# A change to a kernel

A Trainium2 kernel in raw Bass. Each change is traced through the code before it is run; then its result is given, and at the end why.

## The inputs

From the reference program:

~~~python
D_MODEL = 1024
BATCH = 1
SEQ = 2048
DEPTH = 1
HEAD_DIM = 64
MIX_WIDTH = D_MODEL
A_WIDTH = MIX_WIDTH // 4
A_HEADS = A_WIDTH // HEAD_DIM
CHUNK = 128
B_WIDTH = MIX_WIDTH // 2
B_HEADS = B_WIDTH // HEAD_DIM
B_KV_HEADS = B_HEADS // 4
KV_WIDTH = B_KV_HEADS * HEAD_DIM
WINDOW = 128
BLOCK = WINDOW
N_BUCKETS = 32
MAX_DISTANCE = 128
C_WIDTH = MIX_WIDTH - A_WIDTH - B_WIDTH
CONV_WIDTH = 31
IN_WIDTH = 2 * A_WIDTH + B_WIDTH + 2 * KV_WIDTH + 2 * C_WIDTH
N_EXPERTS = 32
N_GROUPS = 4
EXPERTS_PER_GROUP = N_EXPERTS // N_GROUPS
TOP_K = 2
D_EXPERT = D_MODEL // 2
MOE_BLOCK = 128
ALPHA = (2 * DEPTH) ** 0.25
BETA = (8 * DEPTH) ** -0.25
LN_EPS = 1e-5
ADA_SCALE = 0.2
NEG_INF = -1e30
kernel_name = 'hybrid_gmlp_swa_conformer_grouped_moe_encoder'
_drawn_inputs = setup_inputs
def setup_inputs(seed: int = 0) -> dict:
    key = jax.random.key(seed)
    ks = iter(jax.random.split(key, 40))
    def nrm(shape, s=1.0):
        return s * jax.random.normal(next(ks), shape, jnp.float32)
    L = DEPTH
    return {
        'x': nrm((BATCH, SEQ, D_MODEL)),
        'c': nrm((BATCH, D_MODEL)),
        'ada_w': nrm((L, D_MODEL, 6 * D_MODEL), ADA_SCALE * D_MODEL ** -0.5),
        'ada_b': nrm((L, 6 * D_MODEL), 0.02),
        'w_in': nrm((L, D_MODEL, IN_WIDTH), D_MODEL ** -0.5),
        'b_in': nrm((L, IN_WIDTH), 0.02),
        'gmlp_ln_g': 1.0 + nrm((L, A_WIDTH), 0.02),
        'gmlp_ln_b': nrm((L, A_WIDTH), 0.02),
        'gmlp_ws': nrm((L, A_HEADS, CHUNK, CHUNK), CHUNK ** -0.5),
        'gmlp_bs': 1.0 + nrm((L, A_HEADS, CHUNK), 0.02),
        'attn_sink': nrm((L, B_HEADS), 0.5),
        'conv_w': nrm((L, CONV_WIDTH, C_WIDTH), CONV_WIDTH ** -0.5),
        'conv_b': nrm((L, C_WIDTH), 0.02),
        'conv_ln_g': 1.0 + nrm((L, C_WIDTH), 0.02),
        'conv_ln_b': nrm((L, C_WIDTH), 0.02),
        'w_out': nrm((L, MIX_WIDTH, D_MODEL), BETA * MIX_WIDTH ** -0.5),
        'b_out': nrm((L, D_MODEL), 0.02),
        'ln_mix_g': 1.0 + nrm((L, D_MODEL), 0.02),
        'ln_mix_b': nrm((L, D_MODEL), 0.02),
        'w_gate': nrm((L, N_EXPERTS, D_MODEL, D_EXPERT), D_MODEL ** -0.5),
        'w_up': nrm((L, N_EXPERTS, D_MODEL, D_EXPERT), D_MODEL ** -0.5),
        'w_down': nrm((L, N_EXPERTS, D_EXPERT, D_MODEL), BETA * D_EXPERT ** -0.5),
        'ln_ffn_g': 1.0 + nrm((L, D_MODEL), 0.02),
        'ln_ffn_b': nrm((L, D_MODEL), 0.02),
        'rel_bias': nrm((N_BUCKETS, B_HEADS), 0.5),
        'router_w': nrm((D_MODEL, N_EXPERTS), D_MODEL ** -0.5),
        'router_bias': nrm((N_EXPERTS,), 0.01),
    }
def setup_inputs(seed=0):
    import zlib
    import numpy as np
    out = dict(_drawn_inputs(seed))
    spreads = {}
    factors = {'gmlp_ln_g': 3.631,
     'gmlp_ln_b': 4.599,
     'gmlp_bs': 3.406,
     'attn_sink': 8.0,
     'conv_ln_g': 3.731,
     'conv_ln_b': 6.593,
     'ln_ffn_g': 2.827,
     'ln_ffn_b': 2.91}
    for name, (base, spread) in spreads.items():
        noise = np.random.default_rng([zlib.crc32(name.encode()), seed]).standard_normal(out[name].shape)
        drawn = base * np.exp(spread * noise) if base else spread * noise
        out[name] = __import__('jax').numpy.asarray(drawn.astype(out[name].dtype))
    for name, factor in factors.items():
        out[name] = (out[name] * factor).astype(out[name].dtype)
    return out
~~~

## The kernel

This version passes the check below. Parts that the changes do not touch are left out, as marked.

~~~python
import math
from contextlib import ExitStack
import numpy as np
import concourse.bass as bass
from concourse import mybir
ALU = mybir.AluOpType
ACT = mybir.ActivationFunctionType
AX = mybir.AxisListType
F32 = mybir.dt.float32
F32R = mybir.dt.float32r
I32 = mybir.dt.int32
P = 128
D = 1024
SEQ = 2048
TILES = SEQ // P
DC = D // P
HD = 64
A_W, A_HEADS = 256, 4
B_W, B_HEADS, KV_HEADS = 512, 8, 2
C_W, TAPS = 256, 31
HALO = TAPS // 2
CC = C_W // P
# ... lines 23 to 28 left out
BAND = 3 * P
N_BUCKETS, MAX_DISTANCE = 32, 128
E, GROUPS, EPG = 32, 4, 8
DE = D // 2
EC = DE // P
ALPHA = 2 ** 0.25
LN_EPS = 1e-5
NEG = -1e30
HALF = 512
# ... lines 38 to 41 left out
BLOCKS_MIN, BLOCKS_MAX = 2 * SEQ // ROWS, 2 * SEQ // ROWS + E
PIECE = 2
TABLE_ROWS = 2
WORD, N_ALL = range(TABLE_ROWS)
WORD_MAX = 16 * E - 1
LIST_COLS = E * SLOTS
PAD_TILES = 2
RING = 4
NJ = BLOCKS_MAX + 2 * RING
# ... lines 51 to 56 left out
CONST = {}
# ... lines 58 to 132 left out
GATE, VALUE, SGU_V, SGU_U, KEY, VAL, QUERY = range(7)
# ... lines 134 to 137 left out
PER_HALF = 4 * CHUNK_PAIRS
UNITS = 2 * PER_HALF
MACROS = SEQ // HALF
QPAIRS = B_HEADS // 2
EDGE = 32
SPAN = SEQ // 2
# ... lines 144 to 150 stand in the diff
WO_AT = 17
WO_ROWS = DC + 1
# ... lines 153 to 158 left out
def units_up_to(n, kinds):
    return sum(kind_of(i) in kinds for i in range(n + 1))
EMPTIED_BY_ACT = (GATE, SGU_V, SGU_U, VAL)
# ... lines 162 to 168 stand in the diff
        def sem(name):
            keep["done_semaphores"].append(nc.alloc_semaphore(name=name))
            return keep["done_semaphores"][-1]
        const = keep["const"]
        C = {k: const[:, a:b] for k, (a, b) in CONST.items()}
        ident = C["identity"]
        k_all, v_all, carry = keep["k_all"], keep["v_all"], keep["carry"]
        x_raw = keep["x_raw"]
        x_hi = [sb(f"x_hi_{m}", [P, DC, HALF], F32R) for m in range(2)]
        x_lo = [sb(f"x_lo_{m}", [P, DC, HALF], F32R) for m in range(2)]
# ... lines 179 to 210 stand in the diff
        ada_ring = [q_stage[:, :, :, :].rearrange("p a b c -> p (a b c)"),
                    cat_stage[:, :, :, :].rearrange("p a b c -> p (a b c)"),
# ... lines 213 to 218 left out
        banks = [ctx.enter_context(nc.psum_tensor(f"proj_bank{b}", [P, HALF], F32)) for b in range(8)]
# ... lines 220 to 226 left out
        late_used, rows_read, rows_ready, rows_stored = (
            sem("late_used"), sem("rows_read"), sem("rows_ready"), sem("rows_stored"))
        toe_filled, toe_ready, toe_stored, toe_spread = (
            sem("toe_filled"), sem("toe_ready"), sem("toe_stored"), sem("toe_spread"))
        gain_landed, wo_scaled, wo_high, wo_low, wo_hi_stored = (
            sem("gain_landed"), sem("wo_scaled"), sem("wo_high"), sem("wo_low"), sem("wo_hi_stored"))
        wo_landed = [sem(f"wo_raw_landed_{i}") for i in range(2)]
        wo_lo_stored = [sem(f"wo_lo_stored_{i}") for i in range(2)]
# ... lines 235 to 239 left out
        filled, act_emptied, dve_emptied, kq_high = (
            sem("proj_filled"), sem("act_emptied"), sem("dve_emptied"), sem("kq_high"))
        q_stored = [sem(f"q_stored_{i}") for i in range(2)]
        vT_filled, v_eps_ready, v_rstd_ready, v_norm_ready = (
            sem("vT_filled"), sem("v_eps_ready"), sem("v_rstd_ready"), sem("v_norm_ready"))
        mix_filled, mix_emptied, ya_ready = sem("mix_filled"), sem("mix_emptied"), sem("ya_ready")
        val_filled, val_emptied = sem("val_filled"), sem("val_emptied")
        conv_steps, dve_steps = sem("conv_steps"), sem("dve_steps")
        mean_filled, cen_ready, sq_ready, var_filled, std_ready, norm_ready, silu_ready = (
            sem("mean_filled"), sem("cen_ready"), sem("sq_ready"), sem("var_filled"), sem("std_ready"),
            sem("norm_ready"), sem("yc_silu_ready"))
        cat_high, cat_low = sem("cat_high"), sem("cat_low")
        cat_stored = [sem(f"cat_stored_{i}") for i in range(2)]
        q_bias_ready = sem("q_bias_ready")
        late_cat = [cat_stage[:, 0], cat_stage[:, 1], gelu_v, gelu_u, tmp, sig]
        late_cat_high, late_cat_low, yc_stored = sem("late_cat_high"), sem("late_cat_low"), sem("yc_stored")
        def windows_before(h, w):
            return sum(len(LN_WINDOWS[i]) for i in range(h)) + w
# ... lines 258 to 262 left out
        N_STAGED = ya_index(3, 1) + 1
# ... lines 264 to 267 left out
        def y_source(h, c, tap):
            first = EDGE + CONV_FIRST[h] - SPAN * h - HALO + tap
            return y_win[:, c, first:first + CONV_COUNT[h]]
# ... lines 271 to 277 stand in the diff
            sp.dma_start(const[:, :], io["const"]).then_inc(consts_landed, 16)
            sp.dma_start(ada_b[:, :], io["ada_b"]).then_inc(consts_landed, 16)
            sp.dma_start(relb[:, :], io["relb"]).then_inc(consts_landed, 16)
# ... lines 281 to 311 left out
            def store_yc(h, w):
                a, n = LN_WINDOWS[h][w]
# ... lines 314 to 325 stand in the diff
                sp.wait_ge(dve_emptied, units_up_to(n, EMPTIED_BY_DVE))
# ... lines 327 to 339 left out
            for n in range(UNITS):
# ... lines 341 to 369 left out
                if h == 1 and r == 1:
# ... lines 371 to 376 stand in the diff
                        "p (h n) -> p h n", h=B_HEADS),
                        bass.AP(io["toe"], 0, [[4 * P - 1, P], [4 * P * P, B_HEADS], [1, BAND]])
                        ).then_inc(keep["band_landed"], 16)
                    for t in range(2):
                        for slot in range(2):
# ... lines 382 to 396 stand in the diff
            pe.wait_ge(consts_landed, 16 * 5)
            mm(banks[4][0:B_HEADS, :], relb[:, :], onehot, start=True, stop=True).then_inc(toe_filled, 1)
# ... lines 399 to 474 left out
            def conv_mean(h):
                pe.wait_ge(conv_steps, CC * TAPS * (h + 1))
                if h == 0:
# ... lines 478 to 489 stand in the diff
                for w in range(len(LN_WINDOWS[h])):
# ... lines 491 to 497 stand in the diff
                project(n)
# ... lines 499 to 508 left out
                if r == 18:
# ... lines 510 to 519 stand in the diff
                                 nc.vector.tensor_copy)
# ... lines 521 to 632 left out
            def centre(h):
                for w in range(len(LN_WINDOWS[h])):
# ... lines 635 to 641 stand in the diff
                    n, at = LN_WINDOWS[h][w][1], windows_before(h, w)
                    cols = conv_cols(h, w)
                    dve.wait_ge(std_ready, at + 1)
                    nc.vector.reciprocal(std[:, cols], std[:, cols]).then_inc(dve_steps, steps.one())
                    after()
                    tt(conv[:, :, cols], conv[:, :, cols], std[:, cols].unsqueeze(1).to_broadcast([P, CC, n]),
                       ALU.mult).then_inc(norm_ready, 1)
            def split_late_yc(w):
                n = LN_WINDOWS[1][w][1]
                for c in range(CC):
                    dve.wait_ge(late_cat_high, CC * w + c + 1)
                    stage = late_cat[CC * w + c]
                    low(stage[:, 1, 0:n].bitcast(F32R), conv[:, c, conv_cols(1, w)], stage[:, 0, 0:n]
                        ).then_inc(late_cat_low, 1)
# ... lines 656 to 663 left out
            for h in range(2):
                taps = convolve(h)
                for r in range(PER_HALF):
# ... lines 667 to 675 stand in the diff
                        if h == 1 and p == 0 and m == 0:
                            dve.wait_ge(var_filled, len(LN_WINDOWS[0]))
                            copy(y_win[:, :, 0:EDGE], y_win[:, :, SPAN:SPAN + EDGE]).then_inc(dve_steps, steps.one())
# ... lines 679 to 731 left out
                    if r == 13:
# ... lines 733 to 749 stand in the diff
            act.dma_start(b_in[:, :], io["b_in"]).then_inc(params_landed, 16)
            act.dma_start(g_ws[:, :, :], io["g_ws"]).then_inc(params_landed, 16)
            act.dma_start(g_bs[:, :, :], io["g_bs"]).then_inc(params_landed, 16)
# ... lines 753 to 801 left out
            def square(h):
                for w in range(len(LN_WINDOWS[h])):
                    act.wait_ge(cen_ready, windows_before(h, w) + 1)
                    af(y_win[:, :, conv_cols(h, w)], conv[:, :, conv_cols(h, w)], ACT.Square).then_inc(sq_ready, 1)
# ... lines 806 to 812 stand in the diff
                    cols, n = conv_cols(h, w), LN_WINDOWS[h][w][1]
                    at = windows_before(h, w)
# ... lines 815 to 825 left out
            def late_silu(w):
                cols, n, at = conv_cols(1, w), LN_WINDOWS[1][w][1], windows_before(1, w)
                act.wait_ge(norm_ready, at + 1)
                for c in range(CC):
                    last = af(conv[:, c, cols], conv[:, c, cols], ACT.Silu, bias=cw[:, c, TAPS + 2:TAPS + 3],
                              scale=cw[:, c, TAPS + 1:TAPS + 2])
                last.then_inc(silu_ready, 1)
                if w == 0:
                    for slot in range(2):
                        act.wait_ge(cat_stored[slot], 16 * N_STAGED)
                else:
                    act.wait_ge(vT_filled, MACROS)
                    act.wait_ge(cat_low, N_STAGED)
                    act.wait_ge(dve_emptied, units_up_to(PER_HALF + 7, EMPTIED_BY_DVE))
                act.wait_ge(silu_ready, at + 1)
                for c in range(CC):
                    nc.scalar.copy(late_cat[CC * w + c][:, 0, 0:n].bitcast(F32R), conv[:, c, cols]
                                   ).then_inc(late_cat_high, 1)
# ... lines 844 to 854 stand in the diff
                    if n >= 4:
                        act.wait_ge(dve_emptied, units_up_to(n - 3 if p == 1 else n - PER_HALF + 5, EMPTIED_BY_DVE))
# ... lines 857 to 913 left out
                if r == 18:
# ... lines 915 to 926 stand in the diff
            for macro in range(MACROS):
# ... lines 928 to 930 left out
                if macro == 1:
# ... lines 932 to 941 left out
                    for k in range(WO_ROWS):
                        if k + 1 < WO_ROWS:
                            load_wo(k + 1)
# ... lines 945 to 954 stand in the diff
        def sem(name):
            return ctx.enter_context(nc.semaphore(name))
        const = keep["const"]
        C = {k: const[:, a:b] for k, (a, b) in CONST.items()}
        ident = C["identity"]
        k_all, v_all, carry = keep["k_all"], keep["v_all"], keep["carry"]
# ... lines 961 to 985 stand in the diff
# ... lines 986 to 990 left out
# ... lines 991 to 997 stand in the diff
        spent = probs[:, :, :].rearrange("p a b -> p (a b)")
# ... lines 999 to 1009 left out
        S = [ctx.enter_context(nc.psum_tensor(f"psum_scores{g}", [P, HALF], F32)) for g in range(2)]
# ... lines 1011 to 1015 left out
        band_landed, rows_landed, router_landed = keep["band_landed"], sem("rows_landed"), sem("router_landed")
        wo_landed = [sem(f"wo_kept_landed_{k}") for k in range(DC)]
        bias_landed, x_biased = sem("bias_landed"), sem("x_biased")
# ... lines 1019 to 1038 left out
        spare_steps, spare_cleared = sem("spare_steps"), sem("spare_cleared")
# ... lines 1040 to 1042 left out
        half_h2_ready = sem("last_half_h2_ready")
# ... lines 1044 to 1049 stand in the diff
            return (s - lag) // 2 if 0 <= s - lag < TILES and (s - lag) % 2 == 0 else None
        STEPS = TILES + 7
        def blocks_of_tile(t):
            return range(max(t - 1, 0), min(t + 2, TILES))
# ... lines 1054 to 1060 stand in the diff
                if t >= 2:
                    sp.wait_ge(scores_filled, B_HEADS * (t - 1))
# ... lines 1063 to 1075 left out
            def load_first(e, tile, weights, landed, pieces):
# ... lines 1077 to 1079 left out
                for piece in range(pieces):
                    if e > 0:
# ... lines 1082 to 1106 stand in the diff
                    if t == LAST - 1:
                        load_first(0, experts["gate_up_now"], "w_gate_up", "gate_up_landed", DC // PIECE)
                    sp.wait_ge(h2_ready, t + 1)
                    sp.dma_start(io["h2"][t], h2[:, :]).then_inc(h2_stored, 16)
                    sp.wait_ge(x1_ready, t + 1)
                    sp.dma_start(io["x1"][t], x1[:, :]).then_inc(x1_stored, 16)
            load_first(0, experts["down_now"], "w_down", "down_landed", EC // PIECE)
            sp.wait_ge(h2_ready, TILES)
            sp.dma_start(io["h2"][LAST], last_h2).then_inc(h2_stored, 16)
            sp.wait_ge(wo_filled, 2 * TILES)
# ... lines 1117 to 1123 left out
        def _(pe):
            mm, tr = nc.tensor.matmul, nc.tensor.transpose
# ... lines 1126 to 1136 left out
            def scores(t, i):
                n = P * len(blocks_of_tile(t))
# ... lines 1139 to 1144 stand in the diff
                    for g in range(KV_HEADS):
# ... lines 1146 to 1173 left out
                            last.then_inc(wo_filled, 1)
# ... lines 1175 to 1180 stand in the diff
                for c, b in list(enumerate(blocks_of_tile(t)))[chunks.start:chunks.stop]:
# ... lines 1182 to 1229 left out
            for s in range(STEPS):
                z, attn, out, route_of = (tile_at(s, lag) for lag in (0, 1, 2, 3))
                for i in range(QPAIRS):
                    if attn is not None:
                        transpose_probs(attn, i)
                    if z is not None:
# ... lines 1236 to 1241 stand in the diff
                    weigh(attn, range(0, 2))
# ... lines 1243 to 1273 left out
        def _(dve):
# ... lines 1275 to 1306 left out
            def add_bias(t):
# ... lines 1308 to 1314 stand in the diff
                dve.wait_ge(x_biased, t + 1)
# ... lines 1316 to 1339 left out
            def modulate(t):
# ... lines 1341 to 1346 left out
                tt(h2[:, :], h2[:, :], h2_shift[:, :], ALU.add).then_inc(h2_ready, 1)
            def keep_x1(t):
# ... lines 1349 to 1355 stand in the diff
                tt(x1[:, :], x1[:, :], x1_shift[:, :], ALU.add).then_inc(x1_ready, 1)
# ... lines 1357 to 1551 left out
            for s in range(TILES + 1):
# ... lines 1553 to 1556 left out
                for i in range(QPAIRS):
# ... lines 1558 to 1567 left out
                    if i in (0, 3):
# ... lines 1569 to 1574 stand in the diff
                if attn is not None:
# ... lines 1576 to 1581 stand in the diff
                    dve.wait_ge(setup_steps, 3)
                    tt(h2_shift[:, :], h2_shift[:, :], h2[:, :], ALU.add).then_inc(setup_steps, 1)
# ... lines 1584 to 1606 left out
        def _(act):
# ... lines 1608 to 1633 left out
            for s in range(STEPS):
# ... lines 1635 to 1640 left out
                if z is not None:
                    act.wait_ge(sink_arg_ready, z + 1)
                    act.wait_ge(exp_ready, B_HEADS * (z + 1))
                    af(sink_exp[:, :], sink_arg[:, :], ACT.Exp).then_inc(sink_exp_ready, 1)
# ... lines 1645 to 1650 stand in the diff
# ... lines 1651 to 1658 left out
                if attn is not None:
# ... lines 1660 to 1671 stand in the diff
                    af(xn[:, :], r[:, :], ACT.Identity, bias=r_stat[:, 16:17], scale=r_stat[:, 15:16]
                       ).then_inc(xn_ready, 1)
                if route_of is not None:
                    act.wait_ge(logits_filled, route_of + 1)
                    if route_of >= 4:
# ... lines 1677 to 1696 stand in the diff
# ... lines 1697 to 1711 left out
            for s in range(STEPS):
# ... lines 1713 to 1721 left out
                if (u := pair_at(s, 7)) is not None:
# ... lines 1723 to 1729 left out
                    for i in range(2):
                        for choice in range(2):
# ... lines 1732 to 1737 stand in the diff
        def sb(name, shape, dt=F32):
            return ctx.enter_context(nc.sbuf_tensor(name, shape, dt))
# ... lines 1740 to 1749 left out
        def sb(name, shape, dt=F32):
            return ctx.enter_context(nc.sbuf_tensor(name, shape, dt))
# ... lines 1752 to 1754 left out
        C = {k: const[:, a:b] for k, (a, b) in CONST.items()}
# ... lines 1756 to 1767 left out
        list_column, table = C["list_column"].bitcast(I32), keep["table"]
# ... lines 1769 to 1803 left out
        def blocks(engine, but=0):
# ... lines 1805 to 1815 left out
        block = ctx.enter_context(nc.Block())
# ... lines 1817 to 2006 left out
            def square(t):
                act.wait_ge(mean_ready, t + 1)
                if t > 0:
                    act.wait_ge(squares_ready, t)
                af(down_raw[:, 0, 3, :], late(t), ACT.Square, bias=minus_mean[:, t:t + 1],
                   accum_out=squares[:, t:t + 1]).then_inc(squares_ready, 1)
# ... lines 2013 to 2128 left out
            def centre(t):
                dve.wait_ge(squares_ready, t + 1)
                stt(late(t), late(t), minus_mean[:, t:t + 1], out_gain, ALU.add, ALU.mult
                    ).then_inc(centred, 1)
# ... lines 2133 to 2142 left out
def build(nc, io):
    with ExitStack() as ctx:
# ... lines 2145 to 2151 stand in the diff
        keep["expert_width"] = EXPERT_WIDTH
        keep["gate_up_landed"] = [ctx.enter_context(nc.semaphore(f"gate_up_landed_{piece}"))
                                  for piece in range(DC // PIECE)]
        keep["down_landed"] = [ctx.enter_context(nc.semaphore(f"down_landed_{piece}"))
                               for piece in range(EC // PIECE)]
        keep["ids_scattered"] = [ctx.enter_context(nc.semaphore(f"ids_scattered_{i}")) for i in range(2)]
        with ExitStack() as mixing:
            keep["k_all"] = mixing.enter_context(nc.sbuf_tensor("k_all", [P, 2, SEQ], F32R))
            keep["v_all"] = mixing.enter_context(nc.sbuf_tensor("v_all", [P, TILES, KV_W], F32))
            keep["x_raw"] = mixing.enter_context(nc.sbuf_tensor("x_raw", [P, DC, HALF], F32))
# ... lines 2162 to 2169 stand in the diff
    from concourse.bass_utils import run_bass_kernel_spmd
# ... lines 2171 to 2194 left out
    conv = np.concatenate([a["conv_w"][0], a["conv_b"], a["conv_ln_g"], a["conv_ln_b"]], 0)
# ... lines 2196 to 2228 left out
    io = {k: nc.dram_tensor(f"in_{k}", v.shape, mybir.dt.from_np(v.dtype), kind="ExternalInput").ap()
          for k, v in arrays.items()}
    io["out"] = nc.dram_tensor("out", (TILES, P, D), F32, kind="ExternalOutput").ap()
    io["toe"] = nc.dram_tensor("toe_rows", (B_HEADS, P, 4 * P), F32, kind="Internal")
    io["x1"] = nc.dram_tensor("x1_kept", (TILES + PAD_TILES, P, D), F32, kind="Internal").ap()
    io["h2"] = nc.dram_tensor("h2_kept", (TILES + PAD_TILES, P, D), F32, kind="Internal").ap()
    io["toe_row"] = nc.dram_tensor("toe_row_kept", (B_HEADS, 4 * P), F32, kind="Internal").ap()
    io["wo"] = nc.dram_tensor("w_out_kept", (WO_ROWS, P, 2, D), F32, kind="Internal").ap()
    io["mods"] = nc.dram_tensor("mod_rows_kept", (4, D), F32, kind="Internal").ap()
    io["q"] = nc.dram_tensor("q_kept", (TILES, P, QPAIRS, 2, P), F32, kind="Internal").ap()
    io["ya"] = nc.dram_tensor("ya_kept", (TILES, P, 2, 2, P), F32, kind="Internal").ap()
    io["yc"] = nc.dram_tensor("yc_kept", (P, CC, 2, SEQ), F32, kind="Internal").ap()
# ... lines 2241 to 2250 left out
~~~

## The check

Each version is built for the chip and then run in the instruction-level simulator with its race detector on. The run must end, and the outputs must be finite and agree with the reference within bounds. A version can fail by a data race, a semaphore race, a deadlock, NaN or inf, wrong values, a read of memory that it has not written, or a refusal by the build. The simulator fills memory that was never written with NaN and refuses most reads of bytes that still belong to an earlier tile.

## Change 1, to the kernel above

~~~diff
--- before.py
+++ after.py
@@ -144,7 +144,7 @@
 CONV_FIRST = (0, SPAN - EDGE // 2)
 CONV_COUNT = (SPAN - EDGE // 2, SPAN + EDGE // 2)
 LN_WINDOWS = (((0, 512), (512, 496)), ((0, 352), (352, 344), (696, 344)))
-LN_BANKS = (7, 4, 5)
+LN_BANKS = ((7, 4), (7, 3, 6))
 TAPS_AT = {4: 3, 5: 3, 6: 3, 7: 3, 8: 4, 9: 4, 10: 2, 11: 3, 12: 1, 13: 2, 14: 3, 15: 2, 16: 4, 17: 4, 18: 3, 19: 4,
            20: 3, 21: 4, 22: 4, 23: 3}
 ADA_AT = 2
@@ -162,7 +162,7 @@
 EMPTIED_BY_DVE = (VALUE, KEY, QUERY)
 QUERY_CHUNKS = slice(2 * 5, 2 * 7)
 MINUS_SCALE = -HD ** -0.5
-def project_tokens(nc, io, keep):
+def project_tokens(nc, io, keep, block):
     with ExitStack() as ctx:
         def sb(name, shape, dt=F32):
             return ctx.enter_context(nc.sbuf_tensor(name, shape, dt))
@@ -179,32 +179,32 @@
         w_raw = [sb(f"w_raw_{i}", [P, DC, P]) for i in range(2)]
         w_hi = [sb(f"w_hi_{i}", [P, DC, P], F32R) for i in range(2)]
         w_lo = [sb(f"w_lo_{i}", [P, DC, P], F32R) for i in range(2)]
-        sig = sb("sig", [P, 2, HALF])
-        y_win = sb("y_win", [P, CC, EDGE + SPAN + EDGE // 2])
-        conv = sb("conv", [P, CC, SPAN + EDGE // 2])
-        gelu_v, gelu_u = sb("gelu_v", [P, 2, HALF]), sb("gelu_u", [P, 2, HALF])
         v_nat = sb("v_nat", [P, 4, A_W])
         val_T = sb("val_T", [P, HALF])
-        q_stage = sb("q_stage", [P, 2, 2, HALF])
-        cat_stage = sb("cat_stage", [P, 2, 2, HALF])
-        tmp = sb("sgu_tmp", [P, 2, HALF])
-        std = sb("conv_std", [P, SPAN + EDGE // 2])
+        ada_b_rows = sb("ada_b_rows", [P, 2, HALF])
+        mod_rows = ada_b_rows
+        g_ws = sb("g_ws", [P, A_HEADS, P])
+        g_bs = sb("g_bs_rows", [P, A_HEADS, P])
+        g_shift = sb("g_shift", [P, A_W])
+        g_bias = sb("g_bias", [P, 2, P])
+        g_gain = sb("g_gain", [P, 2])
         v_stat = sb("v_stat", [P, 4, 6])
         v_mean = sb("v_mean", [P, 4, 2])
         v_var, v_rstd = sb("v_var", [P, 4]), sb("v_rstd", [P, 4])
         ada_c, ada_sig, ada_silu = sb("ada_c", [P, DC]), sb("ada_sig", [P, DC]), sb("ada_silu", [P, DC])
         ada_b = sb("ada_b_sb", [P, 2 * DC])
-        ada_b_rows = sb("ada_b_rows", [P, 2, HALF])
         mod, mod1 = sb("mod", [P, 2 * DC]), sb("mod1", [P, 2 * DC])
-        mod_rows = sb("mod_rows", [P, 2, HALF])
+        relb = sb("relb", [N_BUCKETS + 1, B_HEADS])
+        q_stage = sb("q_stage", [P, 2, 2, HALF])
+        y_win = sb("y_win", [P, CC, EDGE + SPAN + EDGE // 2])
+        gelu_v, gelu_u = sb("gelu_v", [P, 2, HALF]), sb("gelu_u", [P, 2, HALF])
+        sig = sb("sig", [P, 2, HALF])
+        tmp = sb("sgu_tmp", [P, 2, HALF])
+        conv = sb("conv", [P, CC, SPAN + EDGE // 2])
+        cat_stage = sb("cat_stage", [P, 2, 2, HALF])
+        std = sb("conv_std", [P, SPAN + EDGE // 2])
+        cw = sb("cw", [P, CC, TAPS + 3])
         b_in = sb("b_in_cols", [P, CHUNKS])
-        g_ws = sb("g_ws", [P, A_HEADS, P])
-        g_bs = sb("g_bs_rows", [P, A_HEADS, P])
-        g_gain = sb("g_gain", [P, 2])
-        g_shift = sb("g_shift", [P, A_W])
-        g_bias = sb("g_bias", [P, 2, P])
-        cw = sb("cw", [P, CC, TAPS + 3])
-        relb = sb("relb", [N_BUCKETS + 1, B_HEADS])
         onehot = v_nat[0:N_BUCKETS + 1, 0:2, :].rearrange("p a b -> p (a b)")
         toe = v_nat[0:B_HEADS, 2:4, :].rearrange("p a b -> p (a b)")
         ada_sum = [gelu_v[:, :, :].rearrange("p a b -> p (a b)"), gelu_u[:, :, :].rearrange("p a b -> p (a b)")]
@@ -271,7 +271,6 @@
         def conv_cols(h, w):
             a, n = LN_WINDOWS[h][w]
             return slice(a, a + n)
-        block = ctx.enter_context(nc.Block())
         @block.sync
         def _(sp):
             sp.dma_start(ada_c[:, :], io["c"]).then_inc(consts_landed, 16)
@@ -314,12 +313,6 @@
                 a += CONV_FIRST[h]
                 for c in range(CC):
                     store_cat(yc_index(h, w, c), lambda hl: io["yc"][:, c, hl, a:a + n])
-            def store_late_yc(w):
-                a, n = LN_WINDOWS[1][w]
-                a += CONV_FIRST[1]
-                for c in range(CC):
-                    sp.wait_ge(late_cat_low, CC * w + c + 1)
-                    sp.dma_start(io["yc"][:, c, :, a:a + n], late_cat[CC * w + c][:, :, 0:n]).then_inc(yc_stored, 16)
             def store_q(n):
                 h, p, m, side = unit_of(n)
                 at = units_up_to(n, (QUERY,)) - 1
@@ -371,6 +364,7 @@
                     for w in range(len(LN_WINDOWS[0])):
                         store_yc(0, w)
                 if h == 1 and r == 6:
+                    sp.dma_start(keep["sink"][:, :], io["sink"]).then_inc(keep["band_landed"], 16)
                     sp.wait_ge(toe_spread, 16)
                     sp.wait_ge(x_low, DC * MACROS)
                     sp.dma_start(keep["x_raw"][:, 0:B_HEADS * BAND // HALF, :].rearrange("p a b -> p (a b)").rearrange(
@@ -382,15 +376,7 @@
                             sp.wait_ge(q_stored[slot], 16 * units_up_to(PER_HALF - 1, (QUERY,)))
                         sp.dma_start(keep["q_tile"][:, t].rearrange("p a b c -> p (a b c)").bitcast(F32),
                                      io["q"][t].rearrange("p a b c -> p (a b c)")).then_inc(keep["q_landed"][t], 16)
-            store_late_yc(0)
-            store_late_yc(1)
             store_q(UNITS - 1)
-            store_late_yc(2)
-            for slot in range(2):
-                sp.wait_ge(cat_stored[slot], 16 * N_STAGED)
-                sp.wait_ge(q_stored[slot], 16 * units_up_to(UNITS - 1, (QUERY,)))
-            sp.wait_ge(yc_stored, 16 * len(late_cat))
-            sp.wait_ge(rows_stored, 32)
         @block.tensor
         def _(pe):
             mm, tr = nc.tensor.matmul, nc.tensor.transpose
@@ -478,12 +464,13 @@
                     pe.wait_ge(rows_read, 2)
                 else:
                     pe.wait_ge(std_ready, windows_before(1, 0))
+                    pe.wait_ge(val_emptied, MACROS)
                 pe.wait_ge(v_norm_ready, 2 * h + 2)
                 pe.wait_ge(mix_emptied, 4 * h + 4)
                 for w in range(len(LN_WINDOWS[h])):
                     n = LN_WINDOWS[h][w][1]
                     for c in range(CC):
-                        last = mm(banks[LN_BANKS[w]][:, 0:n], C["mean_c"], conv[:, c, conv_cols(h, w)],
+                        last = mm(banks[LN_BANKS[h][w]][:, 0:n], C["mean_c"], conv[:, c, conv_cols(h, w)],
                                   start=(c == 0), stop=(c == CC - 1))
                     last.then_inc(mean_filled, 1)
             def conv_var(h):
@@ -491,7 +478,7 @@
                     n = LN_WINDOWS[h][w][1]
                     pe.wait_ge(sq_ready, windows_before(h, w) + 1)
                     for c in range(CC):
-                        last = mm(banks[LN_BANKS[w]][:, 0:n], C["mean_c"], y_win[:, c, conv_cols(h, w)],
+                        last = mm(banks[LN_BANKS[h][w]][:, 0:n], C["mean_c"], y_win[:, c, conv_cols(h, w)],
                                   start=(c == 0), stop=(c == CC - 1))
                     last.then_inc(var_filled, 1)
             for n in range(UNITS):
@@ -510,10 +497,12 @@
                     transpose_val(2 * h)
                 if r == 20:
                     transpose_val(2 * h + 1)
-                if r == 24:
-                    conv_mean(h)
-                if r == 25:
-                    conv_var(h)
+                if n == 24:
+                    conv_mean(0)
+                if n == 25:
+                    conv_var(0)
+            conv_mean(1)
+            keep["conv_var"] = conv_var
         @block.vector
         def _(dve):
             tt, ts, stt, copy = (nc.vector.tensor_tensor, nc.vector.tensor_scalar, nc.vector.scalar_tensor_tensor,
@@ -635,7 +624,7 @@
                     n, at = LN_WINDOWS[h][w][1], windows_before(h, w)
                     dve.wait_ge(mean_filled, at + 1)
                     tt(conv[:, :, conv_cols(h, w)], conv[:, :, conv_cols(h, w)],
-                       banks[LN_BANKS[w]][:, 0:n].unsqueeze(1).to_broadcast([P, CC, n]), ALU.subtract
+                       banks[LN_BANKS[h][w]][:, 0:n].unsqueeze(1).to_broadcast([P, CC, n]), ALU.subtract
                        ).then_inc(cen_ready, 1)
             def invert(h):
                 for w in range(len(LN_WINDOWS[h])):
@@ -667,9 +656,6 @@
                     n = PER_HALF * h + r
                     _, p, m, side = unit_of(n)
                     macro, kind, bank = 2 * h + m, kind_of(n), banks[n % 3]
-                    if n == UNITS - 1:
-                        split_late_yc(0)
-                        split_late_yc(1)
                     chunk = 2 * p + side
                     bias = b_in[:, chunk:chunk + 1]
                     if kind == VALUE:
@@ -733,17 +719,16 @@
                         gate_sgu(2 * h)
                     if r == 15:
                         gate_sgu(2 * h + 1)
-                    if r == 24:
-                        centre(h)
-                    if r == 27 and h == 0:
-                        invert(h)
-                    if r == 25 and h == 1:
-                        invert(h)
+                    if n == 24:
+                        centre(0)
+                    if n == 27:
+                        invert(0)
                     if h == 1 and r == 0:
                         split_yc(0)
                     for _ in range(TAPS_AT.get(r, 0) - (1 if r in (10, 12) else 0)):
                         next(taps)
-            split_late_yc(2)
+            centre(1)
+            keep["invert"], keep["split_late_yc"] = invert, split_late_yc
         @block.scalar
         def _(act):
             af = nc.scalar.activation
@@ -806,7 +791,7 @@
             def root(h):
                 for w in range(len(LN_WINDOWS[h])):
                     act.wait_ge(var_filled, windows_before(h, w) + 1)
-                    af(std[:, conv_cols(h, w)], banks[LN_BANKS[w]][:, 0:LN_WINDOWS[h][w][1]], ACT.Sqrt,
+                    af(std[:, conv_cols(h, w)], banks[LN_BANKS[h][w]][:, 0:LN_WINDOWS[h][w][1]], ACT.Sqrt,
                        bias=C["eps"]).then_inc(std_ready, 1)
             def silu(h):
                 for w in range(len(LN_WINDOWS[h])):
@@ -844,11 +829,6 @@
             for n in range(UNITS):
                 h, p, m, side = unit_of(n)
                 r = n % PER_HALF
-                if n == UNITS - 2:
-                    late_silu(0)
-                if n == UNITS - 1:
-                    late_silu(1)
-                    late_silu(2)
                 kind, bank, macro = kind_of(n), banks[n % 3], 2 * h + m
                 bias = b_in[:, 2 * p + side:2 * p + side + 1]
                 if kind == GATE:
@@ -915,12 +895,14 @@
                     keep_val(2 * h)
                 if r == 20:
                     keep_val(2 * h + 1)
-                if r == 24:
-                    square(h)
-                if r == 25:
-                    root(h)
+                if n == 24:
+                    square(0)
+                if n == 25:
+                    root(0)
                 if h == 1 and r == 0:
                     silu(0)
+            square(1)
+            keep["root"], keep["late_silu"] = root, late_silu
         @block.gpsimd
         def _(pool):
             ps = nc.gpsimd
@@ -945,10 +927,21 @@
                         pool.wait_ge(wo_low, k + 1)
                         pool.dma_start(io["wo"][k, :, 0, :], wo_stage_hi).then_inc(wo_hi_stored, 16)
                         pool.dma_start(io["wo"][k, :, 1, :], wo_stage[k % 2]).then_inc(wo_lo_stored[k % 2], 16)
-            pool.wait_ge(wo_hi_stored, 16 * WO_ROWS)
-            for i in range(2):
-                pool.wait_ge(wo_lo_stored[i], 16 * ((WO_ROWS + 1 - i) // 2))
-def attend_tokens(nc, io, keep):
+            for w in range(len(LN_WINDOWS[1])):
+                a, n = LN_WINDOWS[1][w]
+                a += CONV_FIRST[1]
+                for c in range(CC):
+                    pool.wait_ge(late_cat_low, CC * w + c + 1)
+                    pool.dma_start(io["yc"][:, c, :, a:a + n], late_cat[CC * w + c][:, :, 0:n]).then_inc(yc_stored, 16)
+        keep["project"] = {
+            "filled": filled, "units": UNITS, "drained": units_up_to(UNITS - 1, EMPTIED_BY_DVE),
+            "val_emptied": val_emptied, "var_filled": var_filled, "dve_emptied": dve_emptied, "mix_filled": mix_filled, "cat_stored": cat_stored,
+            "staged": 16 * N_STAGED, "q_stored": q_stored, "q_rows": 16 * units_up_to(UNITS - 1, (QUERY,)),
+            "yc_stored": yc_stored, "yc_rows": 16 * len(late_cat), "rows_stored": rows_stored,
+            "wo_hi_stored": wo_hi_stored, "wo_lo_stored": wo_lo_stored, "std_ready": std_ready,
+            "roots": windows_before(2, 0),
+        }
+def attend_tokens(nc, io, keep, block):
     with ExitStack() as ctx:
         def sb(name, shape, dt=F32):
             return ctx.enter_context(nc.sbuf_tensor(name, shape, dt))
@@ -961,25 +954,25 @@
         wo = sb("wo", [P, DC, 2, D], F32R)
         band_bias = keep["x_raw"][:, 0:B_HEADS * BAND // HALF, :].rearrange("p a b -> p (a b)").rearrange(
             "p (h n) -> p h n", h=B_HEADS)
-        sink, minus_sink = sb("sink", [P, B_HEADS]), sb("minus_sink", [P, B_HEADS])
-        x1_gain, x1_shift = sb("x1_gain", [P, D]), sb("x1_shift", [P, D])
-        h2_gain, h2_shift = sb("h2_gain", [P, D]), sb("h2_shift", [P, D])
-        out_bias = sb("out_bias", [P, D])
-        rw = sb("rw", [P, DC, E])
-        rb = sb("rb", [P, E])
+        probs = sb("probs", [P, B_HEADS, BAND])
+        pT = sb("pT", [P, KV_HEADS, 3, QPAIRS, P])
         q = keep["q_tile"]
         yac = sb("yac_tile", [P, 2, 4, 2, P], F32R)
         yb = sb("yb_tile", [P, 2, QPAIRS, 2, P], F32R)
+        r = sb("r", [P, D])
         x_tile = sb("x_tile", [P, 2, D])
-        probs = sb("probs", [P, B_HEADS, BAND])
-        pT = sb("pT", [P, KV_HEADS, 3, QPAIRS, P])
-        r, xn, h2, x1 = (sb(n, [P, D]) for n in ("r", "xn", "h2", "x1"))
+        xn = sb("xn", [P, D])
+        out_bias = keep["x_raw"][:, B_HEADS * BAND // HALF:, :].rearrange("p a b -> p (a b)")
+        h2, x1 = sb("h2", [P, D]), sb("x1", [P, D])
         h2T = sb("h2T", [P, DC, P])
+        x1_gain, x1_shift = sb("x1_gain", [P, D]), sb("x1_shift", [P, D])
+        h2_gain, h2_shift = sb("h2_gain", [P, D]), sb("h2_shift", [P, D])
+        rw = sb("rw", [P, DC, E])
+        rb = sb("rb", [P, E])
         logit_parts = sb("logit_parts", [P, P])
-        neg_max = sb("neg_max", [P, B_HEADS])
-        sink_arg, sink_exp = sb("sink_arg", [P, B_HEADS]), sb("sink_exp", [P, B_HEADS])
-        p_sum, p_inv = sb("p_sum", [P, B_HEADS]), sb("p_inv", [P, B_HEADS])
-        r_stat = sb("r_stat", [P, 20])
+        sink, minus_sink, neg_max, sink_arg, sink_exp, p_sum, p_inv = (
+            keep[n] for n in ("sink", "minus_sink", "neg_max", "sink_arg", "sink_exp", "p_sum", "p_inv"))
+        r_stat, route = keep["r_stat"], keep["route"]
         sc, sel = sb("sc", [P, 2, 2, E]), sb("sel", [P, 2, E])
         beats, ties = sb("beats", [P, 2 * E * EPG]), sb("ties", [P, 2 * E * EPG])
         at_place = sb("at_place", [P, 2, 2, E])
@@ -991,7 +984,6 @@
         total, expert = sb("gate_total", [P, 2]), sb("expert", [P, 2, 2])
         starts = ties[:, 0:4 * (SLOTS - 1)].rearrange("p (a b c) -> p a b c", a=2, b=2)
         n_before, row = sb("n_before", [P, 2, 2]), sb("list_row", [P, 2, 2])
-        route = sb("route", [P, 2, 8])
         addr = sb("addr", [P, 2, 2, 2], I32)
         entry = sb("entry", [P, 2, 2, 2, 2], I32)
         table, list_column = keep["table"], C["list_column"].bitcast(I32)
@@ -1044,6 +1036,7 @@
         counted, table_steps, table_ready = sem("counted"), sem("table_steps"), sem("table_ready")
         n_blocks_ready, of_block_ready, column_ready = sem("n_blocks_ready"), sem("of_block_ready"), sem("column_ready")
         LAST, LAST_PAIR = TILES - 1, TILES // 2 - 1
+        mixed = keep["project"]
         def tile_at(s, lag):
             return s - lag if 0 <= s - lag < TILES else None
         def pair_at(s, lag):
@@ -1054,7 +1047,6 @@
         def band_cols(t):
             first = max(t - 1, 0) - (t - 1)
             return slice(P * first, P * (first + len(blocks_of_tile(t))))
-        block = ctx.enter_context(nc.Block())
         @block.sync
         def _(sp):
             def load_q(t):
@@ -1082,25 +1074,36 @@
                         sp.wait_ge(keep[landed][piece], 16 * e)
                     sp.dma_start(expert_piece(tile, piece), io[weights][pieces * e + piece]
                                  ).then_inc(keep[landed][piece], 16)
-            sp.dma_start(sink[:, :], io["sink"]).then_inc(band_landed, 16)
+            sp.wait_ge(mixed["filled"], mixed["units"])
+            sp.wait_ge(mixed["wo_hi_stored"], 16 * WO_ROWS)
+            for slot in range(2):
+                sp.wait_ge(mixed["wo_lo_stored"][slot], 16 * ((WO_ROWS + 1 - slot) // 2))
             for k in range(DC):
                 sp.dma_start(wo[:, k].rearrange("p a b -> p (a b)").bitcast(F32),
                              io["wo"][k].rearrange("p a b -> p (a b)")).then_inc(wo_landed[k], 16)
                 if k == 1:
+                    for slot in range(2):
+                        sp.wait_ge(mixed["cat_stored"][slot], mixed["staged"])
+                        sp.wait_ge(mixed["q_stored"][slot], mixed["q_rows"])
                     load_out(0)
-                    sp.dma_start(out_bias[:, :], io["wo"][DC, :, 0, :]).then_inc(bias_landed, 16)
                 if k == 3:
-                    sp.dma_start(rw[:, :, :], io["rw"]).then_inc(router_landed, 16)
-                    sp.dma_start(rb[:, :], io["rb"]).then_inc(router_landed, 16)
                     load_q(2)
+            sp.dma_start(out_bias, io["wo"][DC, :, 0, :]).then_inc(bias_landed, 16)
             load_out(1)
-            sp.dma_start(x1_gain[:, :], io["ln_mix_g"]).then_inc(rows_landed, 16)
-            sp.dma_start(x1_shift[:, :], io["ln_mix_b"]).then_inc(rows_landed, 16)
-            sp.dma_start(h2_gain[:, :], io["mods"][2:3, :].to_broadcast([P, D])).then_inc(rows_landed, 16)
-            sp.dma_start(h2_shift[:, :], io["mods"][1:2, :].to_broadcast([P, D])).then_inc(rows_landed, 16)
+            def load_rows():
+                sp.wait_ge(mixed["yc_stored"], mixed["yc_rows"])
+                sp.wait_ge(mixed["rows_stored"], 32)
+                sp.dma_start(x1_gain[:, :], io["ln_mix_g"]).then_inc(rows_landed, 16)
+                sp.dma_start(x1_shift[:, :], io["ln_mix_b"]).then_inc(rows_landed, 16)
+                sp.dma_start(h2_gain[:, :], io["mods"][2:3, :].to_broadcast([P, D])).then_inc(rows_landed, 16)
+                sp.dma_start(h2_shift[:, :], io["mods"][1:2, :].to_broadcast([P, D])).then_inc(rows_landed, 16)
+                sp.dma_start(rw[:, :, :], io["rw"]).then_inc(router_landed, 16)
+                sp.dma_start(rb[:, :], io["rb"]).then_inc(router_landed, 16)
             for s in range(STEPS):
                 if s >= 2 and tile_at(s, -1) is not None:
                     load_q(s + 1)
+                if s == 2:
+                    load_rows()
                 if (t := tile_at(s, 1)) is not None and t > 1:
                     load_out(t)
                 if (t := tile_at(s, 3)) is not None and t < LAST:
@@ -1139,6 +1142,8 @@
                 keys = slice(P * blocks_of_tile(t)[0], P * blocks_of_tile(t)[0] + n)
                 if i == 0:
                     pe.wait_ge(q_landed[t % 2], 16 * (t // 2 + 1))
+                if i == 0 and t == 0:
+                    pe.wait_ge(mixed["dve_emptied"], mixed["drained"])
                 if i > 0 or t > 0:
                     pe.wait_ge(scores_read, B_HEADS * t + 2 * i)
                 for at, (ql, kl) in enumerate(((0, 0), (0, 1), (1, 0))):
@@ -1175,6 +1180,9 @@
             def weigh(t, chunks):
                 n = len(blocks_of_tile(t))
                 if 0 in chunks:
+                    if t == 0:
+                        pe.wait_ge(mixed["val_emptied"], MACROS)
+                        pe.wait_ge(mixed["std_ready"], mixed["roots"])
                     pe.wait_ge(pT_ready, 2 * QPAIRS * (t + 1))
                     if t > 0:
                         pe.wait_ge(yb_low, t)
@@ -1236,6 +1244,8 @@
                         scores(z, i)
                     if out is not None:
                         project(out, i)
+                if s == 0:
+                    keep["conv_var"](1)
                 if route_of is not None:
                     transpose_h2(route_of)
                 if attn is not None:
@@ -1308,7 +1318,7 @@
                 dve.wait_ge(x_landed[t % 2], 16 * (t // 2 + 1))
                 if t == 0:
                     dve.wait_ge(bias_landed, 16)
-                stt(x_tile[:, t % 2, :], x_tile[:, t % 2, :], ALPHA, out_bias[:, :], ALU.mult, ALU.add
+                stt(x_tile[:, t % 2, :], x_tile[:, t % 2, :], ALPHA, out_bias, ALU.mult, ALU.add
                     ).then_inc(x_biased, 1)
             def residual(t):
                 out_n.begin(t)
@@ -1349,7 +1359,6 @@
                 if t > 0:
                     dve.wait_ge(x1_stored, 16 * t)
                 else:
-                    dve.wait_ge(spare_cleared, 32 * PAD_TILES + 32)
                     dve.wait_ge(setup_steps, 7)
                 tt(x1[:, :], xn[:, :], x1_gain[:, :], ALU.mult).then_inc(x1_steps, 1)
                 dve.wait_ge(x1_steps, t + 1)
@@ -1569,6 +1578,8 @@
                         advance(parts, 4)
                 if z is not None:
                     invert_sums(z)
+                if s == 0:
+                    keep["invert"](1)
                 advance(parts, 2)
                 if out is not None:
                     residual(out)
@@ -1576,6 +1587,9 @@
                     low_yb(attn)
                 if out is not None:
                     shift_mean(out)
+                if s == 1:
+                    for w in range(len(LN_WINDOWS[1])):
+                        keep["split_late_yc"](w)
                 if s == 2:
                     dve.wait_ge(rows_landed, 64)
                     tt(h2[:, :], x1_shift[:, :], h2_gain[:, :], ALU.mult).then_inc(setup_steps, 1)
@@ -1645,6 +1659,8 @@
                 if route_of is not None:
                     for part in range(2):
                         act.wait_ge(h2T_filled, 2 * route_of + part + 1)
+                        if route_of == 0:
+                            act.wait_ge(mixed["yc_stored"], mixed["yc_rows"])
                         if route_of > 0:
                             act.wait_ge(parts_filled, route_of)
                         nc.scalar.copy(h2T[:, 4 * part:4 * part + 4, :], T[part][:, :].rearrange(
@@ -1660,12 +1676,16 @@
                     act.wait_ge(o_filled, attn + 1)
                     if attn >= 2:
                         act.wait_ge(wo_filled, 2 * (attn - 1))
+                    if attn == 0:
+                        act.wait_ge(mixed["rows_stored"], 32)
                     nc.scalar.copy(yb[:, attn % 2, :, 0, :], O[:, :].rearrange("p (a b) -> p a b", a=QPAIRS)
                                    ).then_inc(yb_high, 1)
                 if z is not None:
                     normalise(z, range(2, QPAIRS))
                 if out is not None and out < LAST:
                     act.wait_ge(shift_ready, out + 1)
+                    if out == 0:
+                        act.wait_ge(spare_cleared, 32 * PAD_TILES + 32)
                     if out > 0:
                         act.wait_ge(x1_steps, out)
                         act.wait_ge(h2_ready, out)
@@ -1677,20 +1697,24 @@
                         act.wait_ge(sc_read, route_of // 2 - 1)
                     af(sc[:, route_of // 2 % 2, route_of % 2, :], M[:, 0:E], ACT.Exp, scale=-1.0
                        ).then_inc(sc_ready, 1)
+                if s == 0:
+                    keep["root"](1)
+                if s == 1:
+                    for w in range(len(LN_WINDOWS[1])):
+                        keep["late_silu"](w)
             af(sink_exp[:, :], sink_arg[:, :], ACT.Silu)
             act.wait_ge(counted, 3)
             nc.scalar.copy(table[:, N_ALL, :], B[2][0:1, 0:NJ]).then_inc(table_ready, 1)
         @block.gpsimd
         def _(pool):
             ps = nc.gpsimd
-            nc.clear_and_free_semaphores(keep["done_semaphores"])
-            spare = x1[:, :].bitcast(I32)
-            pool.wait_ge(wo_landed[DC - 1], 16)
+            spare = xn[:, :].bitcast(I32)
+            pool.wait_ge(mixed["var_filled"], mixed["roots"])
             ps.memset(spare, 0).then_inc(spare_steps, 1)
             pool.wait_ge(spare_steps, 1)
             for t in range(TILES, TILES + PAD_TILES):
-                pool.dma_start(io["x1"][t], x1[:, :]).then_inc(spare_cleared, 16)
-                pool.dma_start(io["h2"][t], x1[:, :]).then_inc(spare_cleared, 16)
+                pool.dma_start(io["x1"][t], xn[:, :]).then_inc(spare_cleared, 16)
+                pool.dma_start(io["h2"][t], xn[:, :]).then_inc(spare_cleared, 16)
             pool.wait_ge(spare_cleared, 32 * PAD_TILES)
             ps.tensor_copy(spare.rearrange("p (n k a) -> p n k a", a=2, k=P)[:, :, :, 0],
                            C["pad_rows"].unsqueeze(1).to_broadcast([P, LIST_COLS * ROWS // P // P, P])
@@ -1732,6 +1756,7 @@
                             pool.indirect_dma_start(
                                 io["list"], bass.IndirectOffsetOnAxis(addr[:, u % 2, i, choice:choice + 1], 0),
                                 entry[:, u % 2, i, choice, :], None).then_inc(ids_scattered[u % 2], 16)
+            nc.clear_and_free_semaphores(keep["done_semaphores"])
 EXPERT_WIDTH = (DOWN_SLOTS + 1) * EC * D + (GU_SLOTS + 1) * DC * 2 * DE
 def expert_tiles(nc):
     with ExitStack() as ctx:
@@ -2145,7 +2170,11 @@
         keep = {
             name: ctx.enter_context(nc.sbuf_tensor(name, shape, dt))
             for name, shape, dt in (("const", [P, CONST_W], F32), ("carry", [P, E], F32),
-                                    ("table", [1, TABLE_ROWS, NJ], I32))
+                                    ("table", [1, TABLE_ROWS, NJ], I32), ("route", [P, 2, 8], F32),
+                                    ("r_stat", [P, 20], F32), ("sink", [P, B_HEADS], F32),
+                                    ("minus_sink", [P, B_HEADS], F32), ("neg_max", [P, B_HEADS], F32),
+                                    ("sink_arg", [P, B_HEADS], F32), ("sink_exp", [P, B_HEADS], F32),
+                                    ("p_sum", [P, B_HEADS], F32), ("p_inv", [P, B_HEADS], F32))
         }
         keep["done_semaphores"] = []
         keep["expert_tiles"] = expert_tiles(nc)
@@ -2162,8 +2191,9 @@
             keep["q_tile"] = mixing.enter_context(nc.sbuf_tensor("q_tile", [P, 2, QPAIRS, 2, P], F32R))
             keep["band_landed"] = mixing.enter_context(nc.semaphore("band_landed"))
             keep["q_landed"] = [mixing.enter_context(nc.semaphore(f"q_landed_{i}")) for i in range(2)]
-            project_tokens(nc, io, keep)
-            attend_tokens(nc, io, keep)
+            block = mixing.enter_context(nc.Block())
+            project_tokens(nc, io, keep, block)
+            attend_tokens(nc, io, keep, block)
         run_experts(nc, io, keep)
 def kernel(**inputs):
     import concourse.bacc as bacc
~~~

### Trace

1. Hunks, in order.
- `LN_BANKS` becomes per half; the second half uses PSUM banks 7, 3, 6.
- `project_tokens` takes a shared `block`. Its SBUF order changes and `mod_rows` becomes `ada_b_rows`.
- The own `nc.Block()` goes. `store_late_yc` leaves SP for Pool. The sink load moves to h == 1, r == 6.
- SP's closing waits go. `conv_mean` gains `val_emptied`.
- `conv_mean(1)`, `centre(1)` and `square(1)` move after the loops. `conv_var(1)`, `invert(1)`, `root(1)`, `split_late_yc` and `late_silu` go through `keep` into attention steps 0 and 1.
- Pool loses its `wo_*` waits. `keep["project"]` exports semaphores.
- `attend_tokens` reorders SBUF, puts `out_bias` in `x_raw`, and takes small tiles from `keep`.
- SP, PE, DVE, ACT and Pool gain waits. Spare rows use `xn`. The semaphore clear moves to Pool's end.
- `build` opens one block for both phases.

2. Does anything still separate the phases? Before, each function entered its own `nc.Block()`. Now both share one, and the SBUF of `project_tokens` is freed at the exit of its `ExitStack` while its tail work is emitted inside attention. Overlaid bytes are therefore ordered only by semaphores, and a layout is needed.

3. Project layout, in bytes per partition from the common base.
- `x_hi`, `x_lo`: 4 x 16384, to 65536. `w_raw`, `w_hi`, `w_lo`: 6 x 4096, to 90112.
- `v_nat` to 94208, `val_T` to 96256, `ada_b_rows` to 100352, `g_ws` to 102400, `g_bs` to 104448, `g_shift` to 105472, `g_bias` to 106496.
- `g_gain` 8, `v_stat` 96, `v_mean` 32, `v_var` and `v_rstd` 32, the three `ada_*` 96, `ada_b` 64, `mod` and `mod1` 128, `relb` 32: 488, to 106984.
- `q_stage` 8192, to 115176. `y_win` 2 x 1072 x 4 = 8576, to 123752. `gelu_v` to 127848, `gelu_u` to 131944, `sig` to 136040, `tmp` to 140136, `conv` to 148456, `cat_stage` to 156648, `std` after it.
Padding of the small tiles would move the later starts by tens of bytes only.

4. Attend layout, from the same base: `wo` 65536; `probs` to 77824; `pT` to 90112; `yac` to 98304; `yb` to 106496; `r` to 110592; `x_tile` to 118784; `xn` to 122880; `h2` to 126976; `x1` to 131072; `h2T` to 135168; then the gain and shift rows.

5. `wo` covers exactly `x_hi` and `x_lo`. SP first does `sp.wait_ge(mixed["filled"], mixed["units"])`, so every projection matmul has finished with them. The split that wrote them precedes those matmuls. This overlay is ordered.

6. `xn` covers `y_win` bytes. Pool clears it after `pool.wait_ge(mixed["var_filled"], mixed["roots"])`, with roots = 2 + 3 = 5, so all variance matmuls have read `y_win`. ACT's first write of `xn` waits for `spare_cleared`. Ordered as well.

7. `h2`, `x1` and `h2T` cover `gelu_v`, `gelu_u` and `sig`, which hold late `yc` stages. The first `h2` write at s == 2 waits `rows_landed` 64, and those loads follow `sp.wait_ge(mixed["yc_stored"], mixed["yc_rows"])`. The `h2T` copy waits for `yc_stored` itself. The gain rows sit behind the same wait.

8. `x_tile` slot 0 is 110592..114688, wholly in `q_stage` (106984..115176). At k == 1 SP waits both `q_stored` slots before `load_out(0)`. Good.

9. `x_tile` slot 1 is 114688..118784. From 115176 on that is `y_win`, channel 0, columns 0 to 901. Who still uses those columns? `square(1)` writes `y_win[:, :, conv_cols(1, w)]`, columns 0:352, 352:696, 696:1040. `conv_var(1)` reads them with matmuls, and PE issues it at s == 0 after all four `scores(0, i)`.

10. What orders the slot 1 load after those reads? SP's chain before `load_out(1)` is `filled` 56, the `wo_hi` and `wo_lo` stores, `cat_stored`, `q_stored`, and the `load_q(2)` wait `sp.wait_ge(scores_filled, B_HEADS * (t - 1))`, value 8. The eighth increment comes from `scores(0, 3)`, the PE work just ahead of `conv_var(1)`. SP is thus released before the first of those matmuls, which also must wait `sq_ready` from ACT. SP then issues `wo` for k = 4..7 (k = 3 precedes `load_q(2)`), `out_bias` and `load_out(1)` with no `var_filled` wait. The later waits in `load_rows` come at s == 2, behind it.

11. Could `load_out` wait inside? Its body is among the left-out lines. They are unchanged, and `mixed` is a name this change introduces, so they cannot wait on the exported `var_filled`. A wait on attention progress that follows `conv_var(1)` is not excluded by sight; it would be odd for a first use of slot 1, and none is printed. That `load_out` fills `x_tile` is inferred from `x_landed[t % 2]` in `add_bias`.

12. A second place under the same load: `yac` slot 1 is 94208..98304. It covers `val_T` and the first half of `ada_b_rows`, now also `mod_rows`, which feeds the row stores counted by `rows_stored`. ACT guards the other half for `yb` with `act.wait_ge(mixed["rows_stored"], 32)`, but SP waits for `rows_stored` only in `load_rows`, after `load_out(1)`. The store's issue lines are left out, so this is weaker; per the DMA page of the Trainium skill, an earlier issue on a queue would not prove completion.

13. PSUM: `conv_var(1)` uses 7, 3, 6. `weigh` at t == 0 waits `val_emptied` and `std_ready`, and first scores wait `dve_emptied`. Only part of attention's bank map is printed; no conflict is visible.

14. `out_bias` uses `x_raw` rows 6 and 7, the band rows 0 to 5: disjoint. SP's `x_low` wait ends raw use. Late `yc` rows begin at column 1008, so tile 7 is the first to need them; its load follows `load_rows`. `load_out(0)` and `load_out(1)` need only staged rows.

15. The semaphore clear follows the last scatter on Pool, whose inputs depend on routed tiles and so on the earlier waits. The moved sink load raises `band_landed` on the same semaphore by the same total. `r` is written only after the bias chain, beyond `q_stored`.

16. Weighing: the riskiest access is the DMA into `x_tile[:, 1]` against the ACT squares and PE reads in `y_win`. No printed line orders it, and the race detector should report two unordered accesses even if timing happens to spare the values. The `mod_rows` overlay is a second candidate of the same kind. No certain deadlock or build refusal was found. The forecast is a data race, with doubt left by the unseen `load_out` body.

Verdict before the run: it fails with a data race (chance of passing: 27 in 100).

### Result

The version failed with a data race.

~~~text
RaceCondition: Single-core race (core 0)
WRITE(x_tile) without proper synchronization with prior op READ(y_win) which is PE instruction #1584, but this WRITE is only synchronized with PE instructions through #1583. The current op is SDMA packets on HWDGE queue of SP (qSPDynamicHW) engines 0,1,2,3,4,5,6,7,8,9,10,11,12,13,14,15 (#152 on engine 0).
Prior Instruction I-3524 :  PE Matmult wait:S[sq_ready]>=3 out=[dt.float32@proj_bank7_set:[[512, 128], [1, 352]]] in=[dt.float32@y_win_set:[[2144, 128], [1, 352]], dt.float32@const_set+256:[[1270, 128], [1, 128]]] start_tensor_calc=True stop_tensor_calc=False tile_size=(128, 128) tile_position=(0, 0) 
Current Instruction I-3294 :  SP DMACopy out=[dt.float32@x_tile_set+1024:[[2048, 128], [1, 1024]]] in=[dt.float32@in_x_set+131072:[[1024, 128], [1, 1024]]] queue=qSPDynamicHW mode=Copy oob_is_err=True cce_op=AluOpType.bypass single_packet=False ant_dge_precooked=True  update:S[x_tile_landed_1]+=16
~~~

## Trying a fix

Step 10 found it: PE #1584 is the first `conv_var(1)` matmul (`sq_ready` 3, bank 7, 352 columns), while SP was released through #1583. The slot 1 load needs `var_filled` 5 before it. Step 12's `rows_stored` gap under the same load needs its wait there too.

~~~diff
--- before.py
+++ after.py
@@ -1090,4 +1090,6 @@
                     load_q(2)
             sp.dma_start(out_bias, io["wo"][DC, :, 0, :]).then_inc(bias_landed, 16)
+            sp.wait_ge(mixed["var_filled"], mixed["roots"])
+            sp.wait_ge(mixed["rows_stored"], 32)
             load_out(1)
             def load_rows():
~~~

Count 5 covers all variance matmuls of both halves and, through `sq_ready`, ACT's squares. `conv_var(1)` needs no x tile from slot 1, so no cycle is visible; `out_bias` is still loaded ahead of the waits. The row stores likely end early, since `conv_mean(0)` already waits for `rows_read`. No space changes. The main doubt is another overlay in left-out lines that this first race hid, so passing is likelier than not. Chance of passing: 72 in 100.

The patched version failed with a data race.

~~~text
RaceCondition: Single-core race (core 0)
WRITE(down_now) without proper synchronization with prior op READ(x_raw) which is DVE instruction #1104, but this WRITE is only synchronized with DVE instructions through #1103. The current op is SDMA packets on HWDGE queue of SP (qSPDynamicHW) engines 0,1,2,3,4,5,6,7,8,9,10,11,12,13,14,15 (#248 on engine 0).
Prior Instruction I-7252 : DVE TensorScalarPtr wait:S[x_tile_landed_1]>=128 out=[dt.float32@x_tile_set+1024:[[2048, 128], [1, 1024]]] in=[dt.float32@x_tile_set+1024:[[2048, 128], [1, 1024]], 1.189207115002721, dt.float32@x_raw_set+3072:[[4096, 128], [1, 1024]]] op0=AluOpType.mult reverse0=False op1=AluOpType.add reverse1=False apply_transpose=False is_tensor_scalar_addr=False is_scalar_tensor_tensor=True is_tensor_tensor_scan=False negate_second_output=False  update:S[x_biased]++1
[cut]
~~~

### A second try, on top of the first

The first fault is gone; another that it hid now shows. The message, cut after the DVE instruction, sets SP's load of `down_now` against the `stt` of `add_bias(15)`: `x_tile_landed_1` 128 is 16 x 8, for t = 15. Its last operand, at `x_raw` element 3072, is row 6 of 512 columns, where the change put `out_bias`. The line `out_bias = keep["x_raw"]...` set it off; the bias formerly had its own tile. Leaving its loop, SP has `h2_ready` and `x1_ready` only for tile 14, which covers DVE through #1103; `add_bias(15)` is #1104. Its `h2_ready` wait for `TILES` follows the load. SP must therefore wait for the sixteenth `x_biased` before loading `down_now`. Waiting there keeps the overlay; a separate tile would undo it.

~~~diff
--- before.py
+++ after.py
@@ -1116,4 +1116,5 @@
                     sp.wait_ge(x1_ready, t + 1)
                     sp.dma_start(io["x1"][t], x1[:, :]).then_inc(x1_stored, 16)
+            sp.wait_ge(x_biased, TILES)
             load_first(0, experts["down_now"], "w_down", "down_landed", EC // PIECE)
             sp.wait_ge(h2_ready, TILES)
~~~

`add_bias` raises `x_biased` once per tile, so 16 marks the last read of `out_bias`. That read needs `load_out(15)`, which SP issued earlier in its loop, so no cycle is visible, and SP waits for later work of tile 15 anyway. No space changes. The run reached the last tiles, so most overlays have been exercised; what remains is the end of the shared block, the semaphore clear and the experts. Chance of passing: 77 in 100.

The patched version passed the check.

The passing run confirms that both reported races are gone; the patched version was not run on a chip. Of the `rows_stored` wait, "needs its wait there too" is a guess at left-out stores and may be more order than needed. "SP must therefore wait" is too strong: moving the load behind `h2_ready` for `TILES` also orders it. The patch gives up loading slot 1 during `conv_var(1)`, and `down_now` before `add_bias(15)`.

## Why change 1 failed

A write into shared SBUF must be ordered after the last read of the same bytes; both messages state this. Before the change, each phase had its own `nc.Block()`, and `out_bias` had its own tile.

A chip is exposed too. The Trainium skill's architecture overview says engines synchronize only through semaphores, and a load landing between ACT's squares and the matmuls that read them would put input values into the variance. Whether the load wins there was not run.

The trace in hindsight. The forecast was right. Steps 9 and 10 decided it: the overlap of slot 1 with `y_win`, and a release at `scores_filled` 8 just ahead of `conv_var(1)`.

Step 1 is false in "SP, PE, DVE, ACT and Pool gain waits": DVE gains none and loses `dve.wait_ge(spare_cleared, 32 * PAD_TILES + 32)`.

Step 11 rested on the left-out body of `load_out`; `x_tile_landed_1` confirms that it fills slot 1, and the reported race shows that it has no sufficient wait. Step 14 checked `out_bias` in `x_raw` only against the band rows and the earlier raw use; the trace never weighed the later `down_now` load, which gave the second race. Step 3's padding remark and step 15's claim about `r` were guesses.

Step 12's second candidate, the `mod_rows` overlay, was reported by no run. The patched version puts a `rows_stored` wait before `load_out(1)`, so its pass does not show whether left-out lines already ordered that store.

To carry over. When two phases come to share one block and their SBUF overlaps, lay out both in bytes and, for each tile and each slot of a double-buffered one, find the order that puts its first write after the last reads and writes of the bytes under it. A wait met one instruction before the last of these is not enough. Do the same for the next tile that will take over bytes a moved tile now borrows.
